# A change to a kernel

A Trainium2 kernel in Tile. Each change is traced through the code before it is run; then its result is given, and at the end why.

## The inputs

From the reference program:

~~~python
D_MODEL = 1024
BATCH = 1
SEQ = 512
DEPTH = 1
D_CONV = D_MODEL // 2
CONV_WIDTH = 31
GROUP_DIM = 64
N_HEADS = 8
N_KV_HEADS = 2
HEAD_DIM = 64
D_ATTN = N_HEADS * HEAD_DIM
D_KV = N_KV_HEADS * HEAD_DIM
WINDOW = 128
BLOCK = 128
D_IN = 2 * D_CONV + D_ATTN + 2 * D_KV
N_GROUPS = 4
EXPERTS_PER_GROUP = 8
N_EXPERTS = N_GROUPS * EXPERTS_PER_GROUP
TOP_K = 2
D_EXPERT = D_MODEL // 4
ALPHA = (2.0 * DEPTH) ** 0.25
BETA = (8.0 * DEPTH) ** -0.25
EPS = 1e-5
NEG_INF = -1e30
kernel_name = "hymba_conformer_swa_sink_hmoe_deepnorm_adaln"
_drawn_inputs = setup_inputs
def setup_inputs(seed: int = 0) -> dict:
    key = jax.random.key(seed)
    ks = jax.random.split(key, 32)
    L, D = DEPTH, D_MODEL
    nrm = lambda k, shp, s: jax.random.normal(k, shp, jnp.float32) * s
    col_scale = jnp.concatenate([
        jnp.full((2 * D_CONV,), BETA), jnp.ones((D_ATTN + D_KV,)), jnp.full((D_KV,), BETA)])
    return {
        "x": nrm(ks[0], (BATCH, SEQ, D), 1.0),
        "c": nrm(ks[1], (BATCH, D), 1.0),
        "w_ada": nrm(ks[2], (L, D, 6 * D), 0.5 * D ** -0.5),
        "b_ada": nrm(ks[3], (L, 6 * D), 0.02),
        "w_in": nrm(ks[4], (L, D, D_IN), D ** -0.5) * col_scale,
        "b_in": nrm(ks[5], (L, D_IN), 0.02),
        "conv_w": nrm(ks[6], (L, CONV_WIDTH, D_CONV), CONV_WIDTH ** -0.5),
        "conv_b": nrm(ks[7], (L, D_CONV), 0.02),
        "conv_ln_g": 1.0 + nrm(ks[8], (L, D_CONV), 0.02),
        "conv_ln_b": nrm(ks[9], (L, D_CONV), 0.02),
        "conv_out_g": 1.0 + nrm(ks[10], (L, D_CONV), 0.02),
        "sinks": nrm(ks[11], (L, N_HEADS), 0.5),
        "attn_out_g": 1.0 + nrm(ks[12], (L, D_ATTN), 0.02),
        "w_out": nrm(ks[13], (L, D_CONV + D_ATTN, D), (D_CONV + D_ATTN) ** -0.5 * BETA),
        "b_out": nrm(ks[14], (L, D), 0.02),
        "ln1_g": 1.0 + nrm(ks[15], (L, D), 0.02),
        "ln1_b": nrm(ks[16], (L, D), 0.02),
        "w_router_group": nrm(ks[17], (L, D, N_GROUPS), D ** -0.5),
        "b_router_group": nrm(ks[18], (L, N_GROUPS), 0.01),
        "w_router_expert": nrm(ks[19], (L, D, N_EXPERTS), D ** -0.5),
        "b_router_expert": nrm(ks[20], (L, N_EXPERTS), 0.01),
        "w_gate": nrm(ks[21], (L, N_EXPERTS, D, D_EXPERT), D ** -0.5 * BETA),
        "w_up": nrm(ks[22], (L, N_EXPERTS, D, D_EXPERT), D ** -0.5 * BETA),
        "w_down": nrm(ks[23], (L, N_EXPERTS, D_EXPERT, D), D_EXPERT ** -0.5 * BETA),
        "ln2_g": 1.0 + nrm(ks[24], (L, D), 0.02),
        "ln2_b": nrm(ks[25], (L, D), 0.02),
    }
def setup_inputs(seed=0):
    import zlib
    import numpy as np
    out = dict(_drawn_inputs(seed))
    spreads = {}
    factors = {'b_ada': 4.806,
     'b_in': 5.545,
     'conv_b': 7.882,
     'conv_ln_g': 8.0,
     'conv_ln_b': 8.0,
     'conv_out_g': 8.0,
     'sinks': 8.0,
     'attn_out_g': 8.0,
     'b_out': 8.0,
     'ln1_g': 2.848,
     'ln1_b': 2.85,
     'w_router_group': 4.556,
     'b_router_group': 8.0,
     'w_router_expert': 4.519,
     'b_router_expert': 8.0,
     'w_gate': 4.15,
     'w_up': 3.991,
     'w_down': 4.012,
     'ln2_g': 2.859,
     'ln2_b': 2.806}
    for name, (base, spread) in spreads.items():
        noise = np.random.default_rng([zlib.crc32(name.encode()), seed]).standard_normal(out[name].shape)
        drawn = base * np.exp(spread * noise) if base else spread * noise
        out[name] = __import__('jax').numpy.asarray(drawn.astype(out[name].dtype))
    for name, factor in factors.items():
        out[name] = (out[name] * factor).astype(out[name].dtype)
    return out
~~~

## The kernel

This version passes the check below. Parts that the changes do not touch are left out, as marked.

~~~python
from contextlib import ExitStack
import concourse.bass as bass
import concourse.tile as tile
from concourse import mybir
from concourse.masks import make_identity
from concourse._compat import with_exitstack
F32 = mybir.dt.float32
F32R = mybir.dt.float32r
BF = mybir.dt.bfloat16
I32 = mybir.dt.int32
U32 = mybir.dt.uint32
AF = mybir.ActivationFunctionType
# ... lines 13 to 15 left out
P = 128
SEQ = 512
D = 1024
NB = 4
KD = 8
NE = 32
FE = 256
# ... lines 23 to 27 left out
NOSLOT = 4096.0
@with_exitstack
def hymba_block(ctx, tc, x, c, w_ada, b_ada, w_in, b_in, conv_w, conv_b, conv_ln_g, conv_ln_b,
# ... lines 31 to 37 left out
    def pool(name, bufs=1, **kw):
        return ctx.enter_context(tc.tile_pool(name=name, bufs=bufs, **kw))
    cst = pool("cst")
    ringW = pool("ringW", NRW)
    ringS = pool("ringS", NRS)
    dram = pool("dram", space=bass.MemoryType.DRAM)
    ps1 = ExitStack()
    ps = ps1.enter_context(tc.tile_pool(name="ps", bufs=1, space=bass.MemoryType.PSUM))
    mid = ExitStack()
    pm_ = mid.enter_context(tc.tile_pool(name="mid", bufs=1))
# ... lines 48 to 55 left out
    def pstp(name):
        return ps.tile([P, 512], F32, tag="tp", name=name, bufs=2)
    def w4(name, dt=F32):
        return pr.tile([P, D], dt, tag="w4", name=name, bufs=4)
    def k2(name, dt=F32):
        return ph.tile([P, 512], dt, tag="k2", name=name, bufs=3)
    def bcast(ap, n):
        return bass.AP(tensor=ap.tensor, offset=ap.offset, ap=[[0, n]] + [list(a) for a in ap.ap])
    V, S, T, G = nc.vector, nc.scalar, nc.tensor, nc.gpsimd
    class Ring:
        def __init__(self, pl, n):
            self.pl, self.n, self.todo, self.out, self.end = pl, n, [], 0, 0
        def push(self, key, load):
            self.todo.append((key, load))
            self.pump()
        def pump(self):
            while self.todo and self.out < self.end + self.n:
                key, load = self.todo.pop(0)
                ck[key] = self.pl.tile([P, 2048], F32, tag="ck", name="ck_" + "_".join(map(str, key)))
                load(ck[key])
# ... lines 76 to 79 left out
    ck = {}
    RW, RS = Ring(ringW, NRW), Ring(ringS, NRS)
    stc = k2("stc")[0:24, 0:P]
    stg = k2("stg")[0:64, 0:P]
    V.memset(stg, 0.0)
    for i, src in enumerate((c[0], b_ada[0:1024], b_ada[1024:2048])):
        nc.sync.dma_start(stc[8 * i:8 * i + 8, :], src.rearrange("(k p) -> k p", p=P))
    rows = {}
    nrow = [0]
    def stage_rows(key, src, n):
        r = nrow[0]
        rows[key] = r
        nrow[0] += n
        S.dma_start(stg[r:r + n, :], src)
    xacc = cst.tile([P, NB, D], F32, name="xacc")
    for b in range(NB):
        nc.sync.dma_start(xacc[:, b, :], x[b * P:(b + 1) * P, :])
    def load_ada0(a, i):
        def go(t):
            src = w_ada[2 * i * P:2 * (i + 1) * P, 0:2048].rearrange("(kk p) (v h n) -> p kk v h n", kk=2, v=2, h=2)
            tv = t.rearrange("p (kk v n) -> p kk v n", kk=2, v=2)
            for kk in range(2):
                nc.sync.dma_start(tv[:, kk], src[:, kk, :, a, :])
        return go
    def load_in(c0, c1=None):
        def go(t):
            tv = t.rearrange("p (k c) -> p k c", k=KD)
            if c1 is None:
                nc.sync.dma_start(tv, w_in[:, c0:c0 + 256].rearrange("(k p) c -> p k c", p=P))
            else:
                for s, c_ in enumerate((c0, c1)):
# ... lines 111 to 134 left out
    for key, src in (("bq", b_in[0, 1024:1536]), ("ag", attn_out_g[0])):
        r = nrow[0]
        rows[key] = r
        nrow[0] += 4
        sv = src.rearrange("(s j c) -> s j c", s=2, j=4)
        for s in range(2):
            S.dma_start(stg[r:r + 4, s * 64:(s + 1) * 64], sv[s])
    cws = k2("cws")[0:TAPS, :]
    S.dma_start(cws, conv_w[0])
    ident = cst.tile([P, P], F32, name="ident")
    make_identity(nc, ident)
    identb = cst.tile([P, P], BF, name="identb")
    G.tensor_copy(identb, ident)
    sel = cst.tile([P, 2], F32, name="sel")
    V.tensor_add(sel, ident[:, 0:64:32], ident[:, 64:128:32])
# ... lines 150 to 158 left out
    G.affine_select(out=triu, in_=onesb, pattern=[[1, P]], compare_op=ALU.is_gt, fill=0.0,
                    base=0, channel_multiplier=-1)
    maskf = k2("maskf")[:, 0:256]
    V.memset(maskf, 0.0)
    G.affine_select(out=maskf[:, 0:128], in_=maskf[:, 0:128], pattern=[[1, P]],
                    compare_op=ALU.is_gt, fill=BIGN, base=0, channel_multiplier=-1)
    G.affine_select(out=maskf[:, 128:256], in_=maskf[:, 128:256], pattern=[[-1, P]],
                    compare_op=ALU.is_ge, fill=BIGN, base=0, channel_multiplier=1)
    maskb = cst.tile([P, 256], BF, name="maskb")
    G.tensor_copy(maskb, maskf)
    iota1 = cst.tile([P, 512], F32, name="iota1")
    G.iota(iota1, pattern=[[1, 512]], base=1, channel_multiplier=0, allow_small_or_imprecise_dtypes=True)
    iota0 = cst.tile([P, 32], F32, name="iota0")
    G.iota(iota0, pattern=[[1, 32]], base=0, channel_multiplier=0, allow_small_or_imprecise_dtypes=True)
    epst = cst.tile([P, 1], F32, name="epst")
    V.memset(epst, EPS)
    mhalf = cst.tile([P, 1], F32, name="mhalf")
    V.memset(mhalf, -0.5)
# ... lines 177 to 183 stand in the diff
    V.tensor_copy(colc, tp[:, 0:24])
    sil = cst.tile([P, KD], F32, name="sil")
    S.activation(sil, colc[:, 0:KD], AF.Silu)
    crep = cst.tile([P, KD, 32], F32, name="crep")
    V.tensor_copy(crep, sil[:, :, None].to_broadcast([P, KD, 32]))
    bsc1 = cst.tile([P, KD], F32, name="bsc1")
    V.tensor_scalar(bsc1, colc[:, 16:24], 1.0, None, op0=ALU.add)
    tp = pstp("tp_stg")
    T.transpose(tp[:, 0:64], stg, ident[0:64, 0:64])
    col = cst.tile([P, 64], F32, name="col")
    V.tensor_copy(col, tp[:, 0:64])
    def C(key, i=0, n=1):
        r = rows[key] + i
        return col[:, r:r + n]
    cw = cst.tile([P, NB, 32], F32, name="cw")
    tp = pstp("tp_cw")
    for g in range(4):
        T.transpose(tp[:, g * 32:g * 32 + TAPS], cws[:, g * P:(g + 1) * P], ident[:TAPS, :TAPS])
    V.tensor_copy(cw[:, :, 0:TAPS], tp[:, :P].rearrange("p (g t) -> p g t", t=32)[:, :, 0:TAPS])
    xT = ph.tile([P, KD, SEQ], F32, tag="b16", name="xT", bufs=1)
    def x_t(k):
        tp = pstp("tp_x")
        for b in range(NB):
            T.transpose(tp[:, b * P:(b + 1) * P], xacc[:, b, k * P:(k + 1) * P], ident)
        (V.tensor_copy if k % 2 else S.copy)(xT[:, k, :], tp)
    def ada0(acc, a, i):
        t = ck["a0", a, i].rearrange("p (kk v n) -> p kk v n", kk=2, v=2)
        for kk in range(2):
            for v in range(2):
                j = 2 * kk + v
                T.matmul(acc[j * 32:(j + 1) * 32, :], crep[:, 2 * i + kk, :], t[:, kk, v, :], start=i == 0,
                         stop=i == 3, tile_position=(0, j * 32))
# ... lines 216 to 218 left out
    def finish0(acc, a):
        ms = k2("ms0")
        V.tensor_copy(ms, acc)
        pc = pstp("pc0")[:, 0:8]
        for q in range(4):
            T.matmul(pc[:, 2 * q:2 * q + 2], ms[:, q * P:(q + 1) * P], sel, start=True, stop=True)
        pv = pc.rearrange("p (q v) -> p v q", v=2)
        ks = slice(4 * a, 4 * a + 4)
        V.tensor_add(sc1[:, ks], pv[:, 1, :], bsc1[:, ks])
        V.tensor_add(sh1[:, ks], pv[:, 0, :], colc[:, 8 + 4 * a:12 + 4 * a])
    hh = pi.tile([P, KD, SEQ], F32R, name="hh")
    hl = pi.tile([P, KD, SEQ], F32R, name="hl")
    def h_hi(k):
        S.activation(hh[:, k, :], xT[:, k, :], AF.Identity, bias=sh1[:, k:k + 1], scale=sc1[:, k:k + 1])
    def h_lo(k):
        V.tensor_scalar(xT[:, k, :], xT[:, k, :], sc1[:, k:k + 1], sh1[:, k:k + 1], op0=ALU.mult, op1=ALU.add)
        V.tensor_sub(hl[:, k, :], xT[:, k, :], hh[:, k, :].bitcast(F32))
    vp = pm_.tile([P, 4, 30 + SEQ], F32, name="vp")
    V.memset(vp[:, :, 0:30], 0.0)
    kT = pm_.tile([P, SEQ], F32, name="kT")
    vt = pm_.tile([P, NB, P], F32, name="vt")
    units = []
    def src_u(g, half):
        return lambda: [ck["u", g].rearrange("p (k c) -> p k c", k=KD)[:, :, half * P:(half + 1) * P]]
    def src_q(j):
        return lambda: [ck["q", s].rearrange("p (k c) -> p k c", k=KD)[:, :, j * 64:(j + 1) * 64] for s in range(2)]
    def src_kv(half):
        return lambda: [ck["kv",].rearrange("p (k c) -> p k c", k=KD)[:, :, half * P:(half + 1) * P]]
    def split(u, a):
# ... lines 248 to 251 left out
        for i, src in enumerate(srcs):
            cs = slice(i * w, (i + 1) * w)
            S.activation(hi[:, :, cs], src[:, 4 * a:4 * a + 4, :], AF.Copy)
            V.tensor_sub(lo[:, :, cs], src[:, 4 * a:4 * a + 4, :], hi[:, :, cs].bitcast(F32))
        return hi, lo
    def mm(acc, w, a):
        hi, lo = w
        for i, (l, r) in enumerate(((hi, hh), (lo, hh), (hi, hl))):
            for k in range(4):
                T.matmul(acc, l[:, k, :], r[:, 4 * a + k, :], start=a == 0 and i == 0 and k == 0,
                         stop=a == 1 and i == 2 and k == 3)
    vtaps, ptaps = [], []
    def conv_groups(gs):
        yps = {}
        def v(g, j):
            if j == 0:
                V.tensor_scalar(y[:, g, :], vp[:, g, 0:SEQ], cw[:, g, 0:1], C("cb", g), op0=ALU.mult, op1=ALU.add)
            else:
                V.scalar_tensor_tensor(y[:, g, :], vp[:, g, j:j + SEQ], cw[:, g, j:j + 1], y[:, g, :],
                                       op0=ALU.mult, op1=ALU.add)
        def p(g, j):
            if j == 1:
                yps[g] = pm_.tile([P, SEQ], F32, tag="yp", name="yp", bufs=2)
                S.activation(yps[g], vp[:, g, j:j + SEQ], AF.Copy, scale=cw[:, g, j:j + 1])
                return
            t = pm_.tile([P, SEQ], F32, tag="yt", name="yt", bufs=2)
            S.activation(t, vp[:, g, j:j + SEQ], AF.Copy, scale=cw[:, g, j:j + 1])
            G.tensor_tensor(yps[g], yps[g], t, op=ALU.add)
        def m(g):
            G.tensor_tensor(y[:, g, :], y[:, g, :], yps[g], op=ALU.add)
        vs = [0] + list(range(NPT + 1, TAPS))
        vtaps.extend(lambda g=g, j=j: v(g, j) for j in vs for g in gs)
        ptaps.extend(lambda g=g, j=j: p(g, j) for j in range(1, NPT + 1) for g in gs)
        ptaps.extend(lambda g=g: m(g) for g in gs)
    def fill(nv, np_):
        for lst, n in ((vtaps, nv), (ptaps, np_)):
            for _ in range(min(n, len(lst))):
                lst.pop(0)()
    held = {}
    def post_ua(g, acc):
        held[g] = acc
    def post_ub(g, acc):
        sg = pm_.tile([P, 512], F32, tag="sg", name="sg", bufs=2)
        S.activation(sg, acc, AF.Sigmoid, bias=C("bu", 4 + g))
        V.scalar_tensor_tensor(vp[:, g, 30:], held[g], C("bu", g), sg, op0=ALU.add, op1=ALU.mult)
# ... lines 297 to 304 left out
        S.activation(kT, acc, AF.Identity, bias=C("bkv", 0))
    def post_v(acc):
        vT = pm_.tile([P, 512], F32, tag="sg", name="vT", bufs=2)
        S.activation(vT, acc, AF.Identity, bias=C("bkv", 1))
        tp = pstp("tp_v")
        for b in range(NB):
            T.transpose(tp[:, b * P:(b + 1) * P], vT[:, b * P:(b + 1) * P], ident)
        V.tensor_copy(vt.rearrange("p b c -> p (b c)"), tp)
        RW.done()
    for g in range(4):
        units.append((f"u{g}a", src_u(g, 0), lambda a, g=g: post_ua(g, a)))
        units.append((f"u{g}b", src_u(g, 1), lambda a, g=g: post_ub(g, a)))
    for j in range(4):
        units.append((f"q{j}", src_q(j), lambda a, j=j: post_q(j, a)))
    units.append(("k", src_kv(0), post_k))
    units.append(("v", src_kv(1), post_v))
    modd = dram.tile([2, 4, 512], F32, name="modd")
    flat = modd.rearrange("s j n -> s (j n)")
    def later():
        for s in (1, 2):
            acc = psB(f"ada{s}")
            ms = k2(f"ms{s}")
            for j in range(4):
                S.dma_start(ms[j * 32:(j + 1) * 32, :], bcast(b_ada[s * 2048 + j * 512:s * 2048 + (j + 1) * 512], 32))
            for k in range(KD):
                t = ck["a", s, k]
                for j in range(4):
                    T.matmul(acc[j * 32:(j + 1) * 32, :], crep[:, k, :], t[:, j * 512:(j + 1) * 512],
                             start=k == 0, stop=k == KD - 1, tile_position=(0, j * 32))
# ... lines 334 to 341 left out
    def step(n):
        for _ in range(n):
# ... lines 344 to 379 left out
    y = ph.tile([P, KD, SEQ], F32, tag="b16", name="y", bufs=1)
# ... lines 381 to 387 left out
    for i, (u, a) in enumerate(half):
# ... lines 389 to 394 left out
        if a:
            units[u][2](accs[u])
        fill(NVF, NPF)
    sinkb = cst.tile([P, 8], F32, name="sinkb")
    S.dma_start(sinkb, bcast(sinks[0], P))
    brb = cst.tile([P, 40], F32, name="brb")
    V.memset(brb[:, 4:8], -3e38)
    S.dma_start(brb[:, 0:4], bcast(b_rg[0], P))
    S.dma_start(brb[:, 8:40], bcast(b_re[0], P))
    wr = cst.tile([P, KD, 40], F32, name="wr")
    V.memset(wr[:, :, 4:8], 0.0)
    S.dma_start(wr[:, :, 0:4], w_rg[0].rearrange("(p k) g -> p k g", k=KD))
    S.dma_start(wr[:, :, 8:40], w_re[0].rearrange("(p k) g -> p k g", k=KD))
    l1g = cst.tile([P, KD], F32, name="l1g")
    S.dma_start(l1g, ln1_g[0].rearrange("(p k) -> p k", k=KD))
# ... lines 410 to 415 stand in the diff
    S.dma_start(sc2, flat[1, 0:1024].rearrange("(p k) -> p k", k=KD))
    inp.close()
    att = ExitStack()
    pa_ = att.enter_context(tc.tile_pool(name="att", bufs=1, side="right", reuse_waits="tile"))
    def load_wo(o):
        def go(t):
            tv = t.rearrange("p (k c) -> p k c", k=2)
            if o < 2:
                nc.sync.dma_start(tv, w_out[o * 256:(o + 1) * 256, :].rearrange("(k p) c -> p k c", p=P))
            else:
                wv = w_out[512:1024, :].rearrange("(s j c) n -> s c j n", s=2, j=4)
                for s in range(2):
                    nc.sync.dma_start(tv[s * 64:(s + 1) * 64], wv[s][:, 2 * (o - 2):2 * (o - 1), :])
        return go
    for o in range(4):
        RS.push(("wo", o), load_wo(o))
    wo = [ck["wo", i // 2][:, (i % 2) * D:(i % 2 + 1) * D] for i in range(KD)]
# ... lines 433 to 439 left out
        S.activation(rt, pm, AF.Ln, bias=epst)
        S.activation(rt, rt, AF.Exp, scale=-0.5)
# ... lines 442 to 445 left out
    def scores(b):
        k0 = 0 if b else 1
        keys = slice((b - 1 + k0) * P, (b + 1) * P)
        mb = maskb[:, None, k0 * P:].to_broadcast([P, 2, 256 - k0 * P])
        sp = []
        for h in range(2):
            two = [psA("sc").rearrange("p (j n) -> p j n", j=2) for s in range(2)]
            for s in range(2):
                T.matmul(two[s][:, :, k0 * P:], identb, mb, start=True, stop=False, skip_group_check=True)
            for j in range(2):
                for s in range(2):
                    r = slice(s * 64, (s + 1) * 64)
                    T.matmul(two[s][:, j, k0 * P:], qT[r, 2 * h + j, b * P:(b + 1) * P], kT[r, keys],
                             start=False, stop=True, tile_position=(s * 64, 0), skip_group_check=True)
            sp += two
        st_[b] = sp
    def soft(b):
# ... lines 463 to 466 left out
        es = pa_.tile([P, 8], F32, tag="es", name="es", bufs=2)
        rs = pa_.tile([P, 8], F32, tag="rs", name="rs", bufs=2)
        for h in range(2):
            hs = slice(4 * h, 4 * h + 4)
            for i in (2 * h, 2 * h + 1):
                V.tensor_reduce(nm[:, 2 * i:2 * i + 2], sp[i][:, :, k0 * P:], axis=AX.X, op=ALU.max)
            V.scalar_tensor_tensor(nm[:, hs], nm[:, hs], 0.125, sinkj[:, hs], op0=ALU.mult, op1=ALU.max)
            V.tensor_sub(es[:, hs], sinkj[:, hs], nm[:, hs])
            V.tensor_scalar(nm[:, hs], nm[:, hs], -1.0, None, op0=ALU.mult)
# ... lines 476 to 480 left out
            S.activation(es[:, hs], es[:, hs], AF.Exp)
        for h in range(2):
            hs = slice(4 * h, 4 * h + 4)
            V.tensor_add(rs[:, hs], rs[:, hs], es[:, hs])
            V.reciprocal(rs[:, hs], rs[:, hs])
            for i in (2 * h, 2 * h + 1):
                for j in range(2):
                    q = 2 * i + j
                    V.tensor_scalar(ex[:, i, j, k0 * P:], ex[:, i, j, k0 * P:], rs[:, q:q + 1], None, op0=ALU.mult)
        st_[b] = ex
    def values(b):
# ... lines 492 to 494 left out
        for kt in range(k0, 2):
            for s in range(2):
                tp = pstp("tp_p")
                for j in range(4):
                    T.transpose(tp[:, j * P:(j + 1) * P], ex[:, 2 * (j // 2) + s, j % 2, kt * P:(kt + 1) * P], ident)
                pT = pa_.tile([P, 512], F32, tag="pT", name="pT", bufs=4)
                (V.tensor_copy if s else S.copy)(pT, tp)
                pts[kt, s] = pT
        po = psB("po")
        for kt in range(k0, 2):
            for s in range(2):
                T.matmul(po[s * 64:(s + 1) * 64, :], vt[:, b - 1 + kt, s * 64:(s + 1) * 64], pts[kt, s],
                         start=kt == k0, stop=kt == 1, tile_position=(0, s * 64))
# ... lines 508 to 510 left out
    def att_rms(b):
        po, sq = st_[b]
        pm = pstp("pm")
        T.matmul(pm, bd, sq, start=True, stop=True)
# ... lines 515 to 517 left out
    def conv_mean():
        pm = pstp("lnm")
        for g in range(4):
            T.matmul(pm, on512, y[:, g, :], start=g == 0, stop=g == 3)
# ... lines 522 to 524 left out
    def conv_norm():
        pv = pstp("lnv")
        for g in range(4):
            T.matmul(pv, on512, vp[:, g, 0:512], start=g == 0, stop=g == 3)
# ... lines 529 to 531 left out
    def conv_silu():
        for g in range(4):
            i = S.activation(y[:, g, :], y[:, g, :], AF.Silu, bias=C("cbb", g), scale=C("cg", g))
# ... lines 535 to 540 left out
    def conv_rms():
        pms = []
        for g in range(4):
            pms.append(psA("rm"))
            T.matmul(pms[g], bd, vp[:, g, 0:512], start=True, stop=True)
        for g in range(4):
            rt = rstd(pms[g], "rtr")
            V.scalar_tensor_tensor(y[:, g, :], y[:, g, :], C("cog", g), rt, op0=ALU.mult, op1=ALU.mult)
# ... lines 549 to 571 left out
    for j in range(4):
        G.tensor_scalar(wo[4 + j], wo[4 + j], C("ag", j), None, op0=ALU.mult)
    if "yc" in dbg:
        nc.sync.dma_start(dbg["yc"], y)
    mid.close()
    att.close()
    ringB = pool("ringB", NRB, reuse_waits="tile")
    rws = ExitStack()
    pr = rws.enter_context(tc.tile_pool(name="rows", bufs=1, side="right", reuse_waits="tile"))
    row = {}
    for nm_, src in (("g1", flat[0, 0:1024]), ("bo", b_out[0]), ("lg", ln1_g[0]), ("lb", ln1_b[0])):
        row[nm_] = pr.tile([P, D], F32, name="r" + nm_)
        nc.sync.dma_start(row[nm_], bcast(src, P))
    G.tensor_tensor(row["bo"], row["bo"], row["g1"], op=ALU.mult)
    for b in range(NB):
# ... lines 587 to 618 stand in the diff
    prk = psm[:, 0:128].rearrange("p (b e) -> p b e", b=NB)
    pcn = psm[:, 128:160]
    pls = psm[:, 192:352].rearrange("p (b c) -> p b c", b=NB)
    psl = psA("psl")[:, 0:32]
    Gc = cst.tile([P, KD], F32, name="Gc")
    Bc = cst.tile([P, KD], F32, name="Bc")
    Aall = cst.tile([P, NB, 32], BF, name="Aall")
    def router_weights():
        V.tensor_scalar(sc2, sc2, 1.0, None, op0=ALU.add)
        V.tensor_mul(Gc, l1g, sc2)
        V.tensor_mul(Bc, l1b, sc2)
        V.tensor_add(Bc, Bc, sh2)
        Bb = w4("Bb").rearrange("p (k t) -> p k t", k=KD)
        V.tensor_copy(Bb, Bc[:, :, None].to_broadcast([P, KD, P]))
        pl = pstp("tp_rb")
        for k in range(KD):
            T.matmul(pl[:, 0:40], Bb[:, k, :], wr[:, k, :], start=k == 0, stop=k == KD - 1)
        V.tensor_add(brb, brb, pl[:, 0:40])
        V.tensor_mul(wr, wr, Gc[:, :, None].to_broadcast([P, KD, 40]))
# ... lines 638 to 640 left out
    def oproj(b, hf):
        t = xacc[:, b, :]
        if hf == 0:
            sx[b, "st"] = small("st", 12)
        st = sx[b, "st"]
        fs = slice(hf * 512, (hf + 1) * 512)
        po = psA("po")
        for i, k in enumerate([4, 5, 6, 7, 0, 1, 2, 3]):
            T.matmul(po, y[:, k, b * P:(b + 1) * P], wo[k][:, fs], start=i == 0, stop=i == KD - 1)
        tm = k2("tm")
        V.tensor_mul(tm, po, row["g1"][:, fs])
        V.tensor_add(t[:, fs], t[:, fs], tm)
        V.bn_stats(st[:, hf * 6:(hf + 1) * 6], t[:, fs])
    def norm1(b):
# ... lines 655 to 658 left out
        V.tensor_scalar(ve, mv[:, 1:2], EPS, None, op0=ALU.add)
        rst = small("rst", 1)
        G.tensor_tensor(rst, ve, mhalf, op=ALU.pow)
        nmr = small("nmr", 1)
        V.scalar_tensor_tensor(nmr, mv[:, 0:1], -1.0, rst, op0=ALU.mult, op1=ALU.mult)
# ... lines 664 to 666 left out
        h = P if b < NB - 1 else P // 2
        S.activation(xhv[:, 0:h], tv[:, 0:h], AF.Identity, bias=nmr, scale=rst)
        if h < P:
            V.tensor_scalar(xhv[:, h:], tv[:, h:], rst, nmr, op0=ALU.mult, op1=ALU.add)
        nc.sync.dma_start(xhd[b * P:(b + 1) * P, :], xh)
        G.tensor_tensor(tv, xhv, row["lg"].rearrange("t (p k) -> t p k", k=KD), op=ALU.mult)
        G.tensor_tensor(t, t, row["lb"], op=ALU.add)
        sx[b, "xh"] = xh
    def logits(b, pl):
        xh = sx[b, "xh"]
        xhT = w4("xhT").rearrange("p (k t) -> p k t", k=KD)
        for hf in range(2):
            tp = pstp("tp_h")
            for q in range(4):
                T.transpose(tp[:, q * P:(q + 1) * P], xh[:, (4 * hf + q) * P:(4 * hf + q + 1) * P], ident)
            (V.tensor_copy if hf else S.copy)(xhT[:, 4 * hf:4 * hf + 4, :].rearrange("p k t -> p (k t)"), tp)
        for k in range(KD):
            T.matmul(pl, xhT[:, k, :], wr[:, k, :], start=k == 0, stop=k == KD - 1)
    def route(bs, pl, back):
# ... lines 686 to 688 left out
        V.tensor_add(lg, pl, brb[:, None, :].to_broadcast([P, n, 40]))
# ... lines 690 to 698 left out
        V.tensor_tensor(om, iota0[:, None, 0:4].to_broadcast([P, n, 4]), gf[:, :, None].to_broadcast([P, n, 4]),
                        op=ALU.not_equal)
        em = small("em", 32 * n).rearrange("p (b c) -> p b c", b=n)
        for i in range(n):
            V.scalar_tensor_tensor(em[:, i, :].rearrange("p (g e) -> p g e", g=4),
                                   om[:, i, :, None].to_broadcast([P, 4, 8]), BIGN,
                                   lg[:, i, 8:40].rearrange("p (g e) -> p g e", g=4), op0=ALU.mult, op1=ALU.add)
# ... lines 706 to 714 left out
        V.tensor_tensor(E, iota0[:, None, :].to_broadcast([P, 2 * n, 32]), ef[:, :, None].to_broadcast([P, 2 * n, 32]),
                        op=ALU.is_equal)
# ... lines 717 to 719 left out
        V.tensor_sub(dd[:, :, 0:4], lg[:, :, 0:4], g8[:, :, 0:1].to_broadcast([P, n, 4]))
        V.tensor_sub(dd[:, :, 4:6], e8[:, :, 0:2], e8[:, :, 0:1].to_broadcast([P, n, 2]))
        S.activation(dd, dd, AF.Exp)
        back()
        for b in bs:
            T.matmul(prk[:, b, :], triu, Aall[:, b, :], start=True, stop=b == 0, skip_group_check=True)
            for bb in range(b):
                T.matmul(prk[:, b, :], onesb, Aall[:, bb, :], start=False, stop=bb == b - 1, skip_group_check=True)
        gs = small("gs", n)
        V.tensor_reduce(gs, dd[:, :, 0:4], axis=AX.X, op=ALU.add)
        es = small("es", n)
        V.tensor_reduce(es, dd[:, :, 4:6], axis=AX.X, op=ALU.add)
        V.tensor_mul(es, es, gs)
        V.reciprocal(es, es)
        w2 = small("w2", 2 * n).rearrange("p (b k) -> p b k", k=2)
        V.tensor_mul(w2, dd[:, :, 4:6], es[:, :, None].to_broadcast([P, n, 2]))
        V.tensor_copy(s4[:, b0:b0 + n, :, 1].bitcast(F32R), w2)
        V.tensor_sub(s4[:, b0:b0 + n, :, 2], w2, s4[:, b0:b0 + n, :, 1])
        rk = small("rk", 2 * n)
        for i, b in enumerate(bs):
            rt = small("rt", 64).rearrange("p (k e) -> p k e", k=2)
            V.tensor_mul(rt, E[:, 2 * i:2 * i + 2, :], prk[:, b:b + 1, :].to_broadcast([P, 2, 32]))
            V.tensor_reduce(rk[:, 2 * i:2 * i + 2], rt, axis=AX.X, op=ALU.add)
        V.tensor_scalar(rk, rk, 1.0, None, op0=ALU.add)
        for i, b in enumerate(bs):
            L = pr.tile([P, 2, 4, 32], F32R, tag="L", name="L", bufs=2)
            for k in range(2):
                V.tensor_tensor(L[:, k], E[:, 2 * i + k, None, :].to_broadcast([P, 4, 32]),
                                s4[:, b, k, :, None].to_broadcast([P, 4, 32]), op=ALU.mult)
            Rs = []
            for k in range(2):
                R = k2("R", F32R)
                V.tensor_scalar(R, iota1, rk[:, 2 * i + k:2 * i + k + 1], None, op0=ALU.is_equal)
                Rs.append(R)
            for k in range(2):
                first, last = b == 0 and k == 0, b == NB - 1 and k == 1
                for j in range(4):
                    T.matmul(psl[j * 32:(j + 1) * 32, :], Rs[k][:, 0:32].bitcast(F32),
                             L[:, k, :, 8 * j:8 * j + 8].bitcast(F32), start=first, stop=last, tile_position=(0, j * 32), skip_group_check=True)
            for k in range(2):
                first, last = b == 0 and k == 0, b == NB - 1 and k == 1
                T.matmul(ptab, L[:, k].rearrange("p a e -> p (a e)"), Rs[k], start=first, stop=last, skip_group_check=True)
    def nothing():
        pass
    for b in range(NB):
        oproj(b, 0)
        if b == 0:
            router_weights()
        if b:
# ... lines 769 to 775 stand in the diff
    NS = 8 + 4 * 32
    tk = cst.tile([P, NS], F32, name="tk")
# ... lines 778 to 791 stand in the diff
            t = mo.tile([P, D], F32, name=f"xg{n}_{i}")
            G.memset(t, 0.0)
            lst.append(t)
    def gather(slot, t):
        G.indirect_dma_start(out=t, out_offset=None, in_=xhd,
                             in_offset=bass.IndirectOffsetOnAxis(ap=idx[:, slot:slot + 1], axis=0),
                             bounds_check=SEQ - 1, oob_is_err=False)
    gather(0, xgb[0])
    for b in range(NB):
        T.matmul(pcn, onesb, Aall[:, b, :], start=b == 0, stop=b == NB - 1, skip_group_check=True)
    cnt = cst.tile([P, 32], I32, name="cnt")
    V.tensor_copy(cnt, pcn)
# ... lines 804 to 811 stand in the diff
        T.transpose(psx[:, j * P:(j + 1) * P], tab[:, 32 + j * P:32 + (j + 1) * P], ident)
# ... lines 813 to 819 stand in the diff
        nc.sync.dma_start(dbg["x1d"].rearrange("(b p) n -> p b n", p=P), xacc)
        nc.sync.dma_start(dbg["tk"], tk)
        nc.sync.dma_start(dbg["gt"], gt)
        nc.sync.dma_start(dbg["cnt"], cnt)
# ... lines 824 to 833 stand in the diff
        for hf in range(2):
            tp = psR("tp_g")
# ... lines 836 to 843 stand in the diff
            k = 4 + q
# ... lines 845 to 924 stand in the diff
                              skip_runtime_bounds_check_because="counts of 512 tokens")
    def fetch(q, j):
        e = 8 * j + q
        with tc.If(count(e, [ET.Pool]) > 32):
            gather(8 + e, xgx[j])
    def more(q, j, n):
        e = 8 * j + q
        def block(i):
            with tc.If(n > 32 + P * i):
                xt = to_xt(xgx[j])
# ... lines 935 to 944 stand in the diff
            ns[q] = [count(8 * j + q, ENG) for j in range(4)]
    counts(0)
    for j in range(4):
        fetch(0, j)
# ... lines 949 to 968 stand in the diff
        mv = mo.tile([P, 2], F32, tag="mvf", name="mvf", bufs=2)
        V.bn_aggr(mv, st)
        ve = mo.tile([P, 1], F32, tag="vef", name="vef", bufs=2)
        V.tensor_scalar(ve, mv[:, 1:2], EPS, None, op0=ALU.add)
        rst = mo.tile([P, 1], F32, tag="rstf", name="rstf", bufs=2)
        G.tensor_tensor(rst, ve, mhalf, op=ALU.pow)
        nmr = mo.tile([P, 1], F32, tag="nmrf", name="nmrf", bufs=2)
        V.scalar_tensor_tensor(nmr, mv[:, 0:1], -1.0, rst, op0=ALU.mult, op1=ALU.mult)
        S.activation(t, t, AF.Identity, bias=nmr, scale=rst)
# ... lines 978 to 983 stand in the diff
NPF = 3
NRW = 3
NRS = 5
NRB = 7
_INS = ['x', 'c', 'w_ada', 'b_ada', 'w_in', 'b_in', 'conv_w', 'conv_b', 'conv_ln_g', 'conv_ln_b',
        'conv_out_g', 'sinks', 'attn_out_g', 'w_out', 'b_out', 'ln1_g', 'ln1_b', 'w_router_group',
        'b_router_group', 'w_router_expert', 'b_router_expert', 'w_gate', 'w_up', 'w_down', 'ln2_g', 'ln2_b']
_OUTS = [((1, 512, 1024), 'float32')]
def kernel(**inputs):
    import numpy as _np
    import concourse.bacc as _bacc
    from concourse.bass_utils import run_bass_kernel_spmd as _run
    nc = _bacc.Bacc("TRN2", target_bir_lowering=False, num_devices=1)
    arrays, args = {}, []
    for name in _INS:
        a = _np.ascontiguousarray(inputs[name])
        arrays[f"in_{name}_dram"] = a
        args.append(nc.dram_tensor(f"in_{name}_dram", a.shape, mybir.dt.from_np(a.dtype), kind="ExternalInput").ap())
    for i, (shape, dtype) in enumerate(_OUTS):
        dt = mybir.dt.from_np(_np.dtype(dtype))
        args.append(nc.dram_tensor(f"out_{i}_dram", shape, dt, kind="ExternalOutput").ap())
# ... lines 1005 to 1008 left out
~~~

## The check

Each version is built for the chip and then run in the instruction-level simulator with its race detector on. The run must end, and the outputs must be finite and agree with the reference within bounds. A version can fail by a data race, a semaphore race, a deadlock, NaN or inf, wrong values, a read of memory that it has not written, or a refusal by the build. The simulator fills memory that was never written with NaN and refuses most reads of bytes that still belong to an earlier tile. Tile gives a tile its slot at its first write; tiles of one tag take their slots in the order in which the code first writes them, while other ready work may be reordered; a deadlock over slots is found when the kernel is built.

## Change 1, to the kernel above

~~~diff
--- before.py
+++ after.py
@@ -177,7 +177,10 @@
     s4 = cst.tile([P, NB, 2, 4], F32, name="s4")
     V.memset(s4, 1.0)
     for k in range(2):
-        G.iota(s4[:, :, k, 0], pattern=[[P, NB]], base=1, channel_multiplier=1, allow_small_or_imprecise_dtypes=True)
+        for i, r in ((0, 1), (3, 1 + k * SEQ)):
+            G.iota(s4[:, :, k, i], pattern=[[P, NB]], base=r, channel_multiplier=1,
+                   allow_small_or_imprecise_dtypes=True)
+    ybuf = dram.tile([2 * SEQ, D], F32, name="ybuf")
     tp = pstp("tp_stc")
     T.transpose(tp[:, 0:24], stc, ident[0:24, 0:24])
     colc = cst.tile([P, 24], F32, name="colc")
@@ -410,6 +413,11 @@
     l1b = cst.tile([P, KD], F32, name="l1b")
     S.dma_start(l1b, ln1_b[0].rearrange("(p k) -> p k", k=KD))
     step(99)
+    zt = k2("zt")
+    G.memset(zt, 0.0)
+    yz = ybuf.rearrange("(r p) (h n) -> p r h n", p=P, h=2)
+    for r in range(8):
+        S.dma_start(yz[:, r], zt[:, None, :].to_broadcast([P, 2, 512]))
     sh2 = cst.tile([P, KD], F32, name="sh2")
     sc2 = cst.tile([P, KD], F32, name="sc2")
     S.dma_start(sh2, flat[0, 1024:2048].rearrange("(p k) -> p k", k=KD))
@@ -587,32 +595,33 @@
         V.scalar_tensor_tensor(xacc[:, b, :], xacc[:, b, :], ALPHA, row["bo"], op0=ALU.mult, op1=ALU.add)
     G.tensor_scalar(row["lg"], row["lg"], ALPHA, None, op0=ALU.mult)
     G.tensor_scalar(row["lb"], row["lb"], ALPHA, None, op0=ALU.mult)
-    seq = [ringW] * NRW + [ringS] * (NRS - 4) + [ringB] * NRB + [ringS] * 4
-    NR = len(seq)
-    nck = [0]
+    gseq = [ringW] * NRW + [ringB] * NRB
+    dseq = [ringS] * NRS
+    nck = {"g": 0, "d": 0}
     W = {}
-    def echunk(name):
-        r = seq[nck[0] % NR]
-        nck[0] += 1
-        return r.tile([P, 2048], F32, tag="ck", name=name)
+    def echunk(kind, name, dt=F32):
+        r = gseq if kind == "g" else dseq
+        t = r[nck[kind] % len(r)].tile([P, 2048], dt, tag="ck", name=name)
+        nck[kind] += 1
+        return t
     def load_gu(e, a):
-        t = echunk(f"gu{e}_{a}").rearrange("p (m k f) -> p m k f", m=2, k=4)
+        t = echunk("g", f"gu{e}_{a}").rearrange("p (m k f) -> p m k f", m=2, k=4)
         for m, w in enumerate((w_gate, w_up)):
             nc.sync.dma_start(t[:, m], w[e].rearrange("(p k) f -> p k f", k=KD)[:, 4 * a:4 * a + 4, :])
         W[e, a] = t
     def load_dn(e):
-        t = echunk(f"dn{e}").rearrange("p (k n) -> p k n", k=2)
+        t = echunk("d", f"dn{e}").rearrange("p (k n) -> p k n", k=2)
         nc.sync.dma_start(t, w_down[e].rearrange("(k p) n -> p k n", p=P))
         W[e, 2] = t
     loads = []
     for q in range(8):
-        es = [8 * j + q for j in range(4)]
-        for e in es:
-            loads += [lambda e=e, a=a: load_gu(e, a) for a in range(2)] + [lambda e=e: load_dn(e)]
-    def emit_loads(upto):
-        while loads and nck[0] < upto:
-            loads.pop(0)()
-    emit_loads(NR - 4)
+        for e in [8 * j + q for j in range(4)]:
+            loads += [(2, 0, lambda e=e: [load_gu(e, a) for a in range(2)]), (0, 1, lambda e=e: load_dn(e))]
+    def emit_loads(ng, nd):
+        while loads and nck["g"] + loads[0][0] <= ng and nck["d"] + loads[0][1] <= nd:
+            loads.pop(0)[2]()
+    NG, ND = len(gseq), len(dseq)
+    emit_loads(NG, NRS - 4)
     xhd = dram.tile([SEQ, D], F32, name="xhd")
     ptab = psB("ptab")
     psm = psB("psm")
@@ -769,7 +778,7 @@
             logits(b - 1, pls[:, b - 1, :])
         oproj(b, 1)
         norm1(b)
-    emit_loads(NR)
+    emit_loads(NG, ND)
     route([0, 1, 2], pls[:, 0:3, :], nothing)
     logits(3, pls[:, 3, :])
     route([3], pls[:, 3:4, :], nothing)
@@ -778,14 +787,16 @@
     gt = cst.tile([P, NS], F32, name="gt")
     ixa = cst.tile([P, NS], F32, name="ixa")
     idx = cst.tile([P, NS], I32, name="idx")
-    def index(c0, c1):
-        V.tensor_scalar(ixa[:, c0:c1], tk[:, c0:c1], 0.0, NOSLOT, op0=ALU.is_equal, op1=ALU.mult)
-        V.scalar_tensor_tensor(idx[:, c0:c1], tk[:, c0:c1], -1.0, ixa[:, c0:c1], op0=ALU.add, op1=ALU.add)
+    def index(ix, src, c0, c1):
+        V.tensor_scalar(ixa[:, c0:c1], src[:, c0:c1], 0.0, NOSLOT, op0=ALU.is_equal, op1=ALU.mult)
+        V.scalar_tensor_tensor(ix[:, c0:c1], src[:, c0:c1], -1.0, ixa[:, c0:c1], op0=ALU.add, op1=ALU.add)
     V.tensor_copy(tk[:, 0:8], psl[:, 0:8])
-    index(0, 8)
+    index(idx, tk, 0, 8)
     rws.close()
     p1.close()
     mo = pool("mo", side="right", reuse_waits="tile")
+    wk = mo.tile([P, NS], F32, name="wk")
+    idw = mo.tile([P, NS], I32, name="idw")
     xgb, xgx = [], []
     for lst, n in ((xgb, 2), (xgx, 4)):
         for i in range(n):
@@ -804,8 +815,10 @@
     tab = mo.tile([P, 544], F32, name="tab")
     V.memset(tab[:, 512:544], 0.0)
     V.tensor_copy(tab[:, 0:512], ptab)
-    bsl = mo.tile([P, 16], F32, name="bsl")
-    V.tensor_copy(bsl, psl[:, 8:24])
+    bsl = mo.tile([P, 24], F32, name="bsl")
+    V.tensor_copy(bsl, psl[:, 8:32])
+    V.tensor_copy(wk[:, 0:8], bsl[:, 16:24])
+    index(idw, wk, 0, 8)
     V.tensor_add(gt[:, 0:8], bsl[:, 0:8], bsl[:, 8:16])
     psx = pstp("tp_sx")
     for j in range(4):
@@ -813,7 +826,9 @@
     xsl = mo.tile([P, 4, 4, 32], F32, name="xsl")
     V.tensor_copy(xsl.rearrange("p j a e -> p (j a e)"), psx)
     V.tensor_copy(tk[:, 8:NS].rearrange("p (j e) -> p j e", j=4), xsl[:, :, 0, :])
-    index(8, NS)
+    index(idx, tk, 8, NS)
+    V.tensor_copy(wk[:, 8:NS].rearrange("p (j e) -> p j e", j=4), xsl[:, :, 3, :])
+    index(idw, wk, 8, NS)
     V.tensor_add(gt[:, 8:NS].rearrange("p (j e) -> p j e", j=4), xsl[:, :, 1, :], xsl[:, :, 2, :])
     if "xhd" in dbg:
         nc.sync.dma_start(dbg["xhd"], xhd)
@@ -824,10 +839,14 @@
     ps1.close()
     pe = pool("pe", space=bass.MemoryType.PSUM, reuse_waits="tile")
     def psR(name):
-        return pe.tile([P, 512], F32, tag="r", name=name, bufs=7)
+        return pe.tile([P, 512], F32, tag="r", name=name, bufs=8)
     ctx.enter_context(tc.manual_schedule())
     g2r = mo.tile([P, D], F32, name="g2r")
     S.dma_start(g2r, bcast(flat[1, 1024:2048], P))
+    sel4 = mo.tile([P, 32], F32, name="sel4")
+    V.tensor_add(sel4, ident[:, 0:32], ident[:, 32:64])
+    V.tensor_add(sel4, sel4, ident[:, 64:96])
+    V.tensor_add(sel4, sel4, ident[:, 96:128])
     def to_xt(xg, nm="x", between=None):
         xt = mo.tile([P, KD, P], F32, name="xt" + nm)
         tps = []
@@ -836,8 +855,8 @@
             for q in range(4):
                 T.transpose(tp[:, q * P:(q + 1) * P], xg[:, (4 * hf + q) * P:(4 * hf + q + 1) * P], ident)
             tps.append(tp)
-        if between:
-            between()
+            if between and hf == 0:
+                between()
         for q in range(4):
             S.activation(xt[:, q, :], tps[0][:, q * P:(q + 1) * P], AF.Identity, bias=Bc[:, q:q + 1],
                          scale=Gc[:, q:q + 1])
@@ -845,80 +864,71 @@
             V.tensor_scalar(xt[:, k, :], tps[1][:, q * P:(q + 1) * P], Gc[:, k:k + 1], Bc[:, k:k + 1],
                             op0=ALU.mult, op1=ALU.add)
         return xt
-    def gated(gu, up, n):
-        a = mo.tile([P, FE], F32, tag="a", name="a", bufs=2)[:, 0:n]
-        S.activation(a, gu, AF.Silu)
-        V.tensor_mul(a, a, up)
-        return a
-    def a_t(a, at, ks):
-        tp = psR("tp_a")
-        for i in range(len(ks)):
-            T.transpose(tp[:, i * P:(i + 1) * P], a[:, i * P:(i + 1) * P], ident)
-        V.tensor_copy(at[:, ks[0]:ks[-1] + 1, :].rearrange("p k t -> p (k t)"), tp[:, 0:len(ks) * P])
     def new_at():
         return mo.tile([P, 2, P], F32, tag="at", name="at", bufs=2)
+    scatters = []
+    def scatter(slot, y):
+        i = G.indirect_dma_start(out=ybuf, out_offset=bass.IndirectOffsetOnAxis(ap=idw[:, slot:slot + 1], axis=0),
+                                 in_=y, in_offset=None, bounds_check=2 * SEQ - 1, oob_is_err=False)
+        for o in scatters:
+            tc.declare_no_dep(i.ins, o.ins, reason="rows of other slots")
+        scatters.append(i)
+    def put(slot, pys):
+        y = mo.tile([P, D], F32, tag="y", name="y", bufs=2)
+        for n in range(2):
+            fs = slice(n * 512, (n + 1) * 512)
+            V.scalar_tensor_tensor(y[:, fs], pys[n], gt[:, slot:slot + 1], g2r[:, fs], op0=ALU.mult, op1=ALU.mult)
+        scatter(slot, y)
+    last = {}
     def one_hot(slot):
-        oh = mo.tile([P, SEQ], F32R, tag="oh", name="oh", bufs=2)
+        oh = last["r"][:, 0:512]
         V.tensor_scalar(oh, iota1, tk[:, slot:slot + 1], None, op0=ALU.is_equal)
         return oh
     def scaled(slot, py, n):
-        yg = mo.tile([P, 512], F32, tag="yg", name="yg", bufs=2)
-        yh = mo.tile([P, 512], F32R, tag="yh", name="yh", bufs=2)
+        yg = last["f"][:, n * 512:(n + 1) * 512]
+        yh = last["r"][:, 512 + n * 512:1024 + n * 512]
+        yl = last["l"][:, n * 512:512 + n * 512]
         V.scalar_tensor_tensor(yg, py, gt[:, slot:slot + 1], g2r[:, n * 512:(n + 1) * 512], op0=ALU.mult, op1=ALU.mult)
         S.activation(yh, yg, AF.Copy)
-        yl = mo.tile([P, 512], F32R, tag="yl", name="yl", bufs=2)
         (G if n else V).tensor_tensor(yl, yg, yh.bitcast(F32), op=ALU.subtract)
         return yh, yl
-    def combine(oh, ys):
-        for n in range(2):
-            fs = slice(n * 512, (n + 1) * 512)
-            pcs = [psR("pc") for b in range(NB)]
-            for i in range(2):
-                for b, pc in enumerate(pcs):
+    def combine(oh, ys, after=None):
+        for b in range(NB):
+            for n in range(2):
+                fs = slice(n * 512, (n + 1) * 512)
+                pc = psR("pc")
+                for i in range(2):
                     T.matmul(pc, oh[:, b * P:(b + 1) * P], ys[n][i], start=i == 0, stop=i == 1)
-            for b, pc in enumerate(pcs):
                 V.tensor_add(xacc[:, b, fs], xacc[:, b, fs], pc)
-    def base(q, es, xt, mid, nxt):
-        oh = one_hot(q)
-        gu = pe.tile([P, 512], F32, name="gub")
-        for k in range(KD):
-            for j, e in enumerate(es):
-                T.matmul(gu[j * 32:(j + 1) * 32, :], xt[:, k, j * 32:(j + 1) * 32], W[e, k // 4][:, :, k % 4, :],
-                         start=k == 0, stop=k == KD - 1, tile_position=(0, j * 32))
-            if k == 3:
-                mid()
-        a = gated(gu[:, 0:FE], gu[:, FE:2 * FE], FE)
+            if after:
+                after(b)
+    def extra(slot, e, xt, fin):
         at = new_at()
-        xt = nxt(lambda: a_t(a, at, [0, 1]))
-        ys = []
-        for n in range(2):
-            py = psR("py")
-            for k in range(2):
-                for j, e in enumerate(es):
-                    T.matmul(py[j * 32:(j + 1) * 32, :], at[:, k, j * 32:(j + 1) * 32],
-                             W[e, 2][:, k, n * 512:(n + 1) * 512], start=k == 0, stop=k == 1,
-                             tile_position=(0, j * 32))
-            ys.append(scaled(q, py, n))
-        combine(oh, ys)
-        return xt
-    def extra(slot, e, xt):
-        oh = one_hot(slot)
-        at = new_at()
+        oh = one_hot(slot) if fin else None
+        def a_t(a, k):
+            tp = psR("tp_a")
+            T.transpose(tp[:, 0:P], a, ident)
+            V.tensor_copy(at[:, k, :], tp[:, 0:P])
         gus = [psR("gu0"), psR("gu1")]
         for h in range(2):
             for k in range(KD):
                 T.matmul(gus[h][:, 0:FE], xt[:, k, :], W[e, k // 4][:, :, k % 4, h * P:(h + 1) * P],
                          start=k == 0, stop=k == KD - 1)
                 if h and k == 4:
-                    a_t(a, at, [0])
-            a = gated(gus[h][:, 0:P], gus[h][:, P:FE], P)
+                    a_t(a, 0)
+            a = mo.tile([P, P], F32, tag="a", name="a", bufs=2)
+            S.activation(a, gus[h][:, 0:P], AF.Silu)
+            V.tensor_mul(a, a, gus[h][:, P:FE])
         pys = [psR("py0"), psR("py1")]
         for k in range(2):
             if k:
-                a_t(a, at, [1])
+                a_t(a, 1)
             for n in range(2):
                 T.matmul(pys[n], at[:, k, :], W[e, 2][:, k, n * 512:(n + 1) * 512], start=k == 0, stop=k == 1)
-        combine(oh, [scaled(slot, pys[n], n) for n in range(2)])
+        if fin:
+            combine(oh, [scaled(slot, pys[n], n) for n in range(2)])
+        else:
+            put(slot, pys)
     ENG = [ET.PE, ET.Activation, ET.DVE, ET.Pool]
     def count(e, engines):
         return nc.values_load(cnt[0:1, e:e + 1], min_val=0, max_val=SEQ, engines=engines,
@@ -935,10 +945,40 @@
                 if i < 3:
                     with tc.If(n > 32 + P * (i + 1)):
                         gather(8 + 32 * (i + 1) + e, xgx[j])
-                extra(8 + 32 * i + e, e, xt)
+                extra(8 + 32 * i + e, e, xt, q == 7)
                 if i < 3:
                     block(i + 1)
         block(0)
+    def base_gu(e, j, xt, mid):
+        gp = psR("gp")
+        for a in range(2):
+            for i in range(4):
+                T.matmul(gp[i * 32:(i + 1) * 32, :], xt[:, 4 * a + i, j * 32:(j + 1) * 32], W[e, a][:, :, i, :],
+                         start=a == 0, stop=a == 1, tile_position=(0, i * 32))
+            if a == 0:
+                mid()
+        gs = mo.tile([P, 512], F32, tag="gs", name="gs", bufs=2)
+        (V.tensor_copy if j % 2 else S.copy)(gs, gp)
+        return gs
+    def base_a(gs, at, j):
+        ag = psR("ag")[:, 0:128]
+        for i in range(4):
+            T.matmul(ag[:, i * 32:(i + 1) * 32], gs[:, i * P:(i + 1) * P], sel4, start=True, stop=True)
+        sg = mo.tile([P, 64], F32, tag="sg", name="sg", bufs=2)
+        S.activation(sg, ag[:, 0:64], AF.Silu)
+        V.tensor_tensor(at[:, :, j * 32:(j + 1) * 32], sg.rearrange("p (k t) -> p k t", k=2),
+                        ag[:, 64:128].rearrange("p (k t) -> p k t", k=2), op=ALU.mult)
+    def base_down(es, at):
+        pys = []
+        for n in range(2):
+            py = psR("py")
+            for k in range(2):
+                for j, e in enumerate(es):
+                    T.matmul(py[j * 32:(j + 1) * 32, :], at[:, k, j * 32:(j + 1) * 32],
+                             W[e, 2][:, k, n * 512:(n + 1) * 512], start=k == 0, stop=k == 1,
+                             tile_position=(0, j * 32))
+            pys.append(py)
+        return pys
     ns = {}
     def counts(q):
         if q < 8:
@@ -949,20 +989,46 @@
     xt = to_xt(xgb[0], "b")
     for q in range(8):
         es = [8 * j + q for j in range(4)]
-        if q < 7:
-            gather(q + 1, xgb[(q + 1) % 2])
-        for j in range(4):
+        at = mo.tile([P, 2, P], F32, tag="atb", name="atb", bufs=2)
+        gs = None
+        if q == 7:
+            last["r"] = echunk("g", "last_r", F32R)
+            last["l"] = echunk("g", "last_l", F32R)
+            last["f"] = echunk("g", "last_f")
+            oh = None
+        for j, e in enumerate(es):
+            if j == 0 and q < 7:
+                gather(q + 1, xgb[(q + 1) % 2])
+            pend = gs
+            gs = base_gu(e, j, xt, lambda: pend and base_a(pend, at, j - 1))
+            if j == 2:
+                counts(q + 1)
             more(q, j, ns[q][j])
             if q < 7:
                 fetch(q + 1, j)
-        xt = base(q, es, xt, lambda: counts(q + 1),
-                  (lambda f: to_xt(xgb[(q + 1) % 2], "b", f)) if q < 7 else (lambda f: f()))
-        emit_loads(12 * (q + 1) + NR)
-    rows2 = echunk("rw").rearrange("p (a n) -> p a n", a=2)
+            emit_loads(NG + 8 * q + 2 * (j + 1), ND + 4 * q)
+        if q < 7:
+            xt = to_xt(xgb[(q + 1) % 2], "b", lambda: base_a(gs, at, 3))
+        else:
+            base_a(gs, at, 3)
+        pys = base_down(es, at)
+        if q < 7:
+            put(q, pys)
+        emit_loads(NG + 8 * (q + 1), ND + 4 * (q + 1))
+    yb = []
+    for b in range(NB):
+        yb.append(echunk("d", "yb").rearrange("p (k n) -> p k n", k=2))
+        for k in range(2):
+            nc.sync.dma_start(yb[b][:, k, :], ybuf[k * SEQ + b * P:k * SEQ + (b + 1) * P, :])
+    rows2 = echunk("g", "rw").rearrange("p (a n) -> p a n", a=2)
     for i, src in enumerate((ln2_g[0], ln2_b[0])):
-        S.dma_start(rows2[:, i, :], bcast(src, P))
-    for b in range(NB):
+        nc.sync.dma_start(rows2[:, i, :], bcast(src, P))
+    oh = one_hot(7)
+    ys = [scaled(7, pys[n], n) for n in range(2)]
+    def final(b):
         t = xacc[:, b, :]
+        G.tensor_tensor(yb[b][:, 0, :], yb[b][:, 0, :], yb[b][:, 1, :], op=ALU.add)
+        V.tensor_add(t, t, yb[b][:, 0, :])
         st = mo.tile([P, 12], F32, tag="stf", name="stf", bufs=2)
         for hf in range(2):
             V.bn_stats(st[:, hf * 6:(hf + 1) * 6], t[:, hf * 512:(hf + 1) * 512])
@@ -978,6 +1044,7 @@
         V.tensor_mul(t, t, rows2[:, 0, :])
         V.tensor_add(t, t, rows2[:, 1, :])
         nc.sync.dma_start(out[b * P:(b + 1) * P, :], t)
+    combine(oh, ys, final)
 TCK = dict(schedule_with_timeline_sim=True)
 NPT = 15
 NVF = 4
~~~

### Trace

1. Hunks in order.
 - `s4[:, :, k, 3]` now gets an iota with base `1 + k * SEQ`; DRAM tile `ybuf` [1024, 1024] is added.
 - `zt` (tag k2) zeroes `ybuf` through eight DMAs.
 - `echunk` is split: kind "g" cycles over 3 ringW + 7 ringB entries, kind "d" over 5 ringS. `emit_loads` takes two limits.
 - `index` takes a target; `wk` and `idw` are new; `bsl` grows to 24 columns.
 - psR has 8 buffers and tag `gub` goes; `sel4` is new; `between` runs after the first half.
 - `scatter`/`put` are new. `one_hot`, `scaled` and `combine` use tiles `last["r"]`, `last["l"]`, `last["f"]`.
 - `extra` takes `fin`; `base` becomes `base_gu`, `base_a` and `base_down`.
 - The q loop's body is rewritten, the `yb` loads are new, and the closing loop over b becomes `final(b)`.

2. s4 and row indices. Column 3 holds 1 + 512k + 128b + p, at most 1 + 512 + 384 + 127 = 1024. An empty slot sums to 0, so `index` gives 0 - 1 + 4096 = 4095, above `bounds_check=2 * SEQ - 1`, and is dropped. A filled slot gives row 512k + token, unique for each (token, k). psl has columns a*8+q, so column 3 is `psl[:, 24:32]`, and `bsl = psl[:, 8:32]` places it at `bsl[:, 16:24]`, which `wk[:, 0:8]` copies. For the extras, `xsl[:, :, 3, :]` matches. The indexing holds.

3. Zeroing. `yz[:, r]` is [P, 2, 512] and the source is a broadcast of `zt`; r = 0..7 covers 1024 rows. The source may repeat in a DMA; each destination element is named once. Every row of `ybuf` is written before `final` loads it.

4. PSUM. Before, there were 7 "r" plus `gub`; now 8 "r" of one bank each, after `ps1.close()`. During q = 7, `pys` holds two and each `pc` takes one of the 8 "r" slots. In `base_gu`, `gp` is open while `ag` is written, and these are different tiles, so different banks. The four `gp` groups sit in separate quadrants, by `i * 32`; the Trainium skill's PSUM page makes groups in different quadrants of one bank independent. No collision is seen.

5. base_gu algebra. Row group i accumulates k = i and k = 4 + i; `sel4` adds the four 32-row blocks, transposing into 32 columns. `ag` columns i = 0, 1 are the gate halves and 2, 3 the up halves, since W's (m f) free order gives 512 columns. `at[:, k, j*32:...]` then fits `base_down`. The result is right.

6. Ring accounting, normal trips. Expert n in load order owns g tiles 2n and 2n+1 and d tile n. A g tile t reuses the slot of t - 10. At q = 0, j = 0 the limit is 10 + 2, so tiles 10 and 11 follow the reads of tiles 0 and 1 by `base_gu` and `more(0, 0)`. Middle trip q = 3, j = 1: limit 10 + 24 + 4 = 38, so the highest tile is 37, reusing 27, which expert n = 13 (j = 1) has finished with. These close.

7. Ring accounting, end of q = 6. `emit_loads(10 + 56, 5 + 28)` allows 66 and 33, so all 64 g and 32 d tiles are issued before q = 7. Counter g is 64.

8. The `last` tiles. At q = 7 the code calls `echunk("g", "last_r", F32R)`, then "last_l", then "last_f", with indices 64, 65, 66. Modulo 10 these are 4, 5, 6, and entries 3..9 of `gseq` are ringB. So all three come from ringB, whose count is `NRB = 7`. Which slots can be free there?

9. The q = 7 weights are g tiles 56..63. Modulo 10: 56, 57, 58, 59 give 6..9, ringB; 60, 61, 62 give 0..2, ringW; 63 gives 3, ringB. So ringB holds 56, 57, 58, 59 and 63, five of seven slots. The other two are those of 54 and 55 (q = 6, j = 3), released after `more(6, 3)`. Two slots are free, and three tiles are wanted; the third must take the slot of one of q = 7's own weights, first 56, which is `W[7, 0]`.

10. When is the third first written? At q = 7, j = 0, `base_gu(7, 0)` is followed by `more(7, 0, ...)`. Its `block(0)` calls `extra(8 + e, e, xt, q == 7)` with `fin` true. Writes in order: `oh = one_hot(slot)` writes `last["r"]` (54's slot). Then `scaled(slot, pys[0], 0)` writes `yg` in `last["f"]` (55's slot), `yh` in `last["r"]` again, and `yl` in `last["l"]`, the third. Slots go by first write, so `last["l"]` must wait for the release of a live weight tile. In call order instead, `last["f"]` would be third, with the same shortage.

11. Could 56 be released by then? After `extra`, `block(0)` goes on with `if i < 3: block(i + 1)`, and `block(1)` calls `extra` again with the same e = 7. That `extra` runs `W[e, k // 4][:, :, k % 4, h * P:(h + 1) * P]` for k = 0..7, reading tiles 56 and 57, and so do `block(2)` and `block(3)`. A release depends on all accessors, whether or not an If is taken at run time. So the first write of `yl` waits for matmuls that stand behind it.

12. Can those matmuls run first? They follow `combine(oh, ...)` of `block(0)` on TensorE, which reads `ys[n][1]`, that is `yl`. The nested If is also inside the same block sequence, and `tc.manual_schedule()` is in force. Tiles 58, 59 and 63 do not help: they are read later still, at j = 1 and j = 3. The cycle is closed: `yl` waits for 56, 56 waits for `block(1)`, and `block(1)` stands behind the reads of `yl`. No data values enter into it.

13. Remaining places. "yb" tiles are d indices 32..35, reusing 27..30, released by `base_down` of q = 7. `rw` is g 67, after 57. `put` uses two y buffers, freed by their scatters. `declare_no_dep` between scatters rests on unique rows, shown in step 2. `final` reads `ybuf` after the scatters, and `ybuf` is a tracked tile.

14. Weighing. Row indices, banks and algebra hold. The certain fault is the ringB shortage at q = 7, j = 0: three long-lived tiles, two free slots, and the third freed only by later readers. It is met on every schedule, and slot deadlocks are found when the kernel is built, before any value or race can show. The forecast is a deadlock over slots.

Verdict before the run: it deadlocks (chance of passing: 5 in 100).

### Result

The version deadlocked.

~~~text
DeadlockException: Deadlock detected!
Tile last_r_11152 (needed by I-11166, BassTileConditionalBlock from kernel.py::943) is waiting for a slot of tag 'ck' of pool 'ringB' (bufs=7); only 5 of that tag's slots are held (by gu15_0_10182, gu15_1_10185, gu31_1_11146, gu7_0_9888, gu7_1_9891), but this control-flow block can't start until as many are free as its body uses.
Tile yb_12836 (needed by I-12837, InstDMACopy from kernel.py::1022) is waiting for a slot of tag 'ck' of pool 'ringS' (bufs=5); all of that tag's slots are held by dn15_11133, dn23_11141, dn31_11149, dn7_9894, yb_12833.
If the tiles on a line above must be live at the same time, raise bufs= for their tag or give some of them another tag.
  line 1072, in kernel: with tile.TileContext(nc, **TCK) as tc:
~~~

## Trying a fix

Steps 8 to 12 found this fault: `last_r_11152` waits for `ringB` (bufs=7), where five slots hold gu7_0, gu7_1, gu15_0, gu15_1 and gu31_1, while the body needs three. The `yb_12836` line follows from it. `ringS` has a fifth slot that `last_f` can take.

~~~diff
--- before.py
+++ after.py
@@ -995,5 +995,5 @@
             last["r"] = echunk("g", "last_r", F32R)
             last["l"] = echunk("g", "last_l", F32R)
-            last["f"] = echunk("g", "last_f")
+            last["f"] = echunk("d", "last_f")
             oh = None
         for j, e in enumerate(es):
~~~

`last_r` and `last_l` now fit the two free slots of `ringB`. `last_f` becomes d tile 32 and takes the slot of d tile 27, ahead of the first `yb` in code order. The four `yb` tiles then take the slots of dn7, dn15, dn23 and dn31, free after `base_down`, so five slots suffice. Pool sizes do not grow. The remaining risk is a race or a wrong dependency around `ybuf` that the deadlock hid. Chance of passing: 72 in 100.

The patched version passed the check.

The run confirms that `last_r`, `last_l` and `last_f` can all be placed and that the four `yb` tiles still get slots; it was not run on a chip. The patch cures the fault. It gives up an overlap: the first `yb` load could take the fifth `ringS` slot early, and now waits for a slot of q = 7's down weights. The scatters' `declare_no_dep` was not tested alone.

## Why change 1 failed

The rule comes from the message: this control-flow block can't start until as many of that tag's slots are free as its body needs for the tiles that it first writes. The block of `more(7, 0, ...)` (I-11166, whose line 943 is `with tc.If(n > 32 + P * i):` in the changed file) first-writes all three `last` tiles through `one_hot` and `scaled`, and `extra` in the same block reads the two q = 7 gate and up tiles of expert 7. Their slots cannot be released before it runs, and those of experts 15 and 31 are read only after it.

Before the change, `oh`, `yg`, `yh` and `yl` had tags of their own in `mo` with `bufs=2`. The one tile besides weights that this part drew from the rings was `rw`, after the last expert.

On a chip. The build stops while the instructions are being ordered, so no program exists and nothing reaches a chip.

The trace in hindsight. Step 9 decided it: its five held tiles and two free slots are those of the message.

Step 10, "`last["l"]` must wait": the message has `last_r` waiting, since the whole block needs its free slots before its first instruction. The cycle through `block(1)` in steps 11 and 12 is therefore not needed; the block's own reads of expert 7's weights suffice.

Step 6, "the highest tile is 37": at q = 3, j = 1 the d limit is 5 + 12 = 17, so d tile 17 blocks the queue and the highest g tile is 35, reusing 25.

Step 13, "27..30, released by `base_down` of q = 7": d tile 27 belongs to q = 6; only 28 to 30 belong to q = 7. In the patched version the `yb` tiles are d 33 to 36 and reuse 28 to 31. Steps 3 and 13 also have `final` loading or reading `ybuf`; the `yb` DMAs ahead of it do that, and `final` reads only `yb`.

The check accepted the scatters' `declare_no_dep` in the patched version, which proves no more than that run.

To carry over. When tiles of a shared tag are first written inside a conditional block, count the slots of that pool and tag that can be free before the block against the slots that its body needs for those tiles. Do not count as free a slot whose tile the block itself or code kept behind it (here by `manual_schedule`) still reads.
